# A change to a kernel

A Trainium2 kernel in Tile for eight cores. Each change is traced through the code before it is run; then its result is given, and at the end why.

## The inputs

From the reference program:

~~~python
D_MODEL = 1024
BATCH = 1
SEQ = 256
DEPTH = 2
HEAD_DIM = 64
CONV_CH = D_MODEL // 4
FOX_HEADS = (D_MODEL // 4) // HEAD_DIM
DIL_HEADS = (D_MODEL // 2) // HEAD_DIM
FOX_W = FOX_HEADS * HEAD_DIM
DIL_W = DIL_HEADS * HEAD_DIM
CONV_K = 31
DIL_CONFIGS = ((128, 1), (512, 4), (2048, 16))
BLK = 128
ROPE_THETA = 10000.0
D_FF = 2816
ALPHA = (2 * DEPTH) ** 0.25
BETA = (8 * DEPTH) ** -0.25
LN_EPS = 1e-5
FORGET_BIAS_CENTER = 3.0
IN_WIDTHS = (CONV_CH, CONV_CH, FOX_W, FOX_W, FOX_W, FOX_HEADS, DIL_W, DIL_W, DIL_W)
IN_COLS = sum(IN_WIDTHS)
SPLIT_POINTS = tuple(int(v) for v in np.cumsum(IN_WIDTHS)[:-1])
kernel_name = "hymba_style_conv_fox_dilated_deepnorm"
_drawn_inputs = setup_float32
def setup_float32(seed: int = 0) -> dict:
    key = jax.random.key(0)
    ks = jax.random.split(key, 12)
    f32 = jnp.float32
    x = jax.random.normal(ks[0], (BATCH, SEQ, D_MODEL), f32)
    w_in = jax.random.normal(ks[1], (DEPTH, D_MODEL, IN_COLS), f32) * D_MODEL ** -0.5
    w_o = jax.random.normal(ks[2], (DEPTH, D_MODEL, D_MODEL), f32) * (D_MODEL ** -0.5) * BETA
    forget_bias = FORGET_BIAS_CENTER + 0.5 * jax.random.normal(ks[3], (DEPTH, FOX_HEADS), f32)
    conv_w = jax.random.normal(ks[4], (DEPTH, CONV_K, CONV_CH), f32) * CONV_K ** -0.5
    conv_b = 0.02 * jax.random.normal(ks[5], (DEPTH, CONV_CH), f32)
    conv_ln_g = 1.0 + 0.02 * jax.random.normal(ks[6], (DEPTH, CONV_CH), f32)
    conv_ln_b = 0.02 * jax.random.normal(ks[7], (DEPTH, CONV_CH), f32)
    ffn_w_in = jax.random.normal(ks[8], (DEPTH, 2, D_MODEL, 2 * D_FF), f32) * D_MODEL ** -0.5
    ffn_w_out = jax.random.normal(ks[9], (DEPTH, 2, D_FF, D_MODEL), f32) * (D_FF ** -0.5) * BETA
    ln_g = 1.0 + 0.02 * jax.random.normal(ks[10], (DEPTH, 3, D_MODEL), f32)
    ln_b = 0.02 * jax.random.normal(ks[11], (DEPTH, 3, D_MODEL), f32)
    return {"x": x, "w_in": w_in, "w_o": w_o, "forget_bias": forget_bias,
            "conv_w": conv_w, "conv_b": conv_b, "conv_ln_g": conv_ln_g,
            "conv_ln_b": conv_ln_b, "ffn_w_in": ffn_w_in, "ffn_w_out": ffn_w_out,
            "ln_g": ln_g, "ln_b": ln_b}
def setup_float32(seed=0):
    import zlib
    import numpy as np
    out = dict(_drawn_inputs(seed))
    spreads = {}
    factors = {'conv_b': 8.0, 'conv_ln_g': 22.221, 'conv_ln_b': 22.446, 'forget_bias': 26.488}
    for name, (base, spread) in spreads.items():
        noise = np.random.default_rng([zlib.crc32(name.encode()), seed]).standard_normal(out[name].shape)
        drawn = base * np.exp(spread * noise) if base else spread * noise
        out[name] = __import__('jax').numpy.asarray(drawn.astype(out[name].dtype))
    for name, factor in factors.items():
        out[name] = (out[name] * factor).astype(out[name].dtype)
    return out
def setup_inputs():
    return {k: jnp.asarray(v).astype(jnp.bfloat16) for k, v in setup_float32(0).items()}
~~~

## The kernel

This version passes the check below.

~~~python
import math
import numpy as np
import ml_dtypes
import concourse.bass as bass
from concourse import mybir
BF = mybir.dt.bfloat16
F32 = mybir.dt.float32
ALU = mybir.AluOpType
AF = mybir.ActivationFunctionType
AX = mybir.AxisListType.X
GROUPS = [list(range(8))]
P = 128
D = 1024
C = 8
SEQ = 256
DEPTH = 2
DFF = 2816
FS = DFF // 8
MT = 3
NT = 16
ALPHA = (2 * DEPTH) ** 0.25
EPS = 1e-5
NEG = -1.0e30
GMIN = -40.0
KC = 31
def input_shard_spec():
    eight = ("core_a", "core_b", "hbm")
    return {
        "ffn_w_out": (None, None, eight, None),
        "forget_bias": (None, ("core_a", "core_b")),
    }
def _bf_consts():
    ident = np.eye(P)
    rt = np.arange(P)
    sel = (rt[:, None] % NT == np.arange(NT)[None, :]).astype(np.float64)
    ones_d = np.full((P, P), 1.0 / D)
    ones_c = np.full((P, P), 1.0 / 256)
    cols = [ident, sel, 0.5 * sel, ones_d, ones_c]
    for half in range(2):
        q = half * P + np.arange(P)[:, None]
        k = np.arange((half + 1) * P)[None, :]
        dist = q - k
        cnt = ((dist >= 0) & (dist <= 128)).astype(int)
        cnt = cnt + ((dist >= 0) & (dist % 4 == 0)) + ((dist >= 0) & (dist % 16 == 0))
        lg = np.where(cnt > 0, np.log(np.maximum(cnt, 1)), NEG)
        hi = lg.astype(ml_dtypes.bfloat16).astype(np.float64)
        lo = np.where(cnt > 0, lg - hi, 0.0)
        causal = np.where(dist >= 0, 0.0, NEG)
        cols += [hi, causal, lo]
    return np.concatenate(cols, axis=1).astype(ml_dtypes.bfloat16)
def _f32_consts():
    inv = 1.0 / (10000.0 ** (np.arange(0, 64, 2, dtype=np.float32) / 64.0))
    ang = np.arange(SEQ, dtype=np.float32)[None, :] * np.concatenate([inv, inv])[:, None].astype(np.float32)
    cos, sin = np.cos(ang), np.sin(ang)
    sin = np.concatenate([-sin[:32], sin[32:]], axis=0)
    cos2 = np.concatenate([cos / 8.0, cos], axis=0)
    sin2 = np.concatenate([sin / 8.0, sin], axis=0)
    j = np.arange(P)
    tri = np.where(j[:, None] <= j[None, :], -1.0, 0.0)
    negones = np.full((P, P), -1.0)
    return np.concatenate([cos2, sin2, tri, negones], axis=1).astype(np.float32)
def kernel(tc, ins, outs):
    nc = tc.nc
    x, out = ins["x"], outs[0]
    pid = nc.partition_id()
    bfc = _bf_consts()
    f32c = _f32_consts()
    bf_dram = nc.inline_tensor(bfc, name="bf_consts")
    f32_dram = nc.inline_tensor(f32c, name="f32_consts")
    from contextlib import ExitStack
    with ExitStack() as st:
        wp = st.enter_context(tc.sbuf_pool(name="weights", bufs=1))
        sb = st.enter_context(tc.sbuf_pool(name="work", bufs=2))
        ps_big = st.enter_context(tc.psum_pool(name="psbig", bufs=4))
        ps_part = st.enter_context(tc.psum_pool(name="pspart", bufs=2))
        ps_ln = st.enter_context(tc.psum_pool(name="psln", bufs=2))
        xs = wp.tile([P, 2, D], BF, name="xs")
        cb = wp.tile([P, bfc.shape[1]], BF, name="cb")
        nc.sync.dma_start(out=xs[:, 0, :], in_=x[0, 0:P, :])
        nc.sync.dma_start(out=cb[:], in_=bf_dram[:, :])
        nc.sync.dma_start(out=xs[:, 1, :], in_=x[0, P:2 * P, :])
        wi, wo = [], []
        def load_ffn(i, pieces):
            l, k = divmod(i, 2)
            t = wp.tile([P, C, 2, MT * P], BF, name=f"wi{i}")
            o = wp.tile([P, MT, D], BF, name=f"wo{i}")
            nc.gpsimd.memset(t[:, :, :, FS:], 0.0)
            nc.gpsimd.memset(o[96:P, 2, :], 0.0)
            src = ins["ffn_w_in"][l, k].rearrange("(c p) f -> p c f", p=P)
            step = C // pieces
            for g in range(2):
                for c0 in range(0, C, step):
                    nc.sync.dma_start(
                        out=t[:, c0:c0 + step, g, 0:FS],
                        in_=src[:, c0:c0 + step, bass.ds(pid * FS + g * DFF, FS)],
                    )
            osrc = ins["ffn_w_out"][l, k]
            nc.sync.dma_start(out=o[:, 0:2, :], in_=osrc[0:2 * P, :].rearrange("(m p) f -> p m f", p=P))
            nc.sync.dma_start(out=o[0:96, 2, :], in_=osrc[2 * P:FS, :])
            wi.append(t)
            wo.append(o)
        NV = 97
        wm, wcv, woa, woy, fbias = [], [], [], [], []
        def load_mixer(l):
            t = wp.tile([P, C, 384 + NV], BF, name=f"wm{l}")
            src = ins["w_in"][l].rearrange("(c p) f -> p c f", p=P)
            head = pid // 2
            segs = [
                (0, 1284 + pid * 64, 64),
                (64, 1796 + pid * 64, 64),
                (256, 512 + head * 64, 64),
                (320, 768 + head * 64, 64),
                (384, 2308 + pid * 64, 64),
                (448, 1024 + pid * 32, 32),
                (480, 1280 + head, 1),
            ]
            for dst, off, n in segs:
                nc.sync.dma_start(out=t[:, :, dst:dst + n], in_=src[:, :, bass.ds(off, n)])
            for b in (0, 64):
                nc.gpsimd.tensor_copy(t[:, :, 128 + b:128 + b + 32], t[:, :, b + 32:b + 64])
                nc.gpsimd.tensor_copy(t[:, :, 128 + b + 32:128 + b + 64], t[:, :, b:b + 32])
            cv = wp.tile([P, C, 512], BF, name=f"wcv{l}")
            nc.sync.dma_start(out=cv[:], in_=src[:, :, 0:512])
            a = wp.tile([P, 2, D], BF, name=f"woa{l}")
            nc.sync.dma_start(out=a[:], in_=ins["w_o"][l, 0:256, :].rearrange("(c p) f -> p c f", p=P))
            y = wp.tile([96, D], BF, name=f"woy{l}")
            nc.sync.dma_start(out=y[0:64, :], in_=ins["w_o"][l, bass.ds(512 + pid * 64, 64), :])
            nc.sync.dma_start(out=y[64:96, :], in_=ins["w_o"][l, bass.ds(256 + pid * 32, 32), :])
            fb = wp.tile([P, 1], BF, name=f"fb{l}")
            nc.sync.dma_start(out=fb[:], in_=ins["forget_bias"][l, :].partition_broadcast(P))
            wm.append(t); wcv.append(cv); woa.append(a); woy.append(y); fbias.append(fb)
        load_ffn(0, 2)
        prow = wp.tile([P, P], BF, name="prow")
        crow = wp.tile([P, P], BF, name="crow")
        nc.vector.memset(prow[:], 0.0)
        nc.vector.memset(crow[:], 0.0)
        nc.scalar.dma_start(out=prow[0:48, :], in_=ins["ln_g"].rearrange("l i (c p) -> (l i c) p", p=P))
        nc.scalar.dma_start(out=prow[48:96, :], in_=ins["ln_b"].rearrange("l i (c p) -> (l i c) p", p=P))
        for n, nm in enumerate(("conv_b", "conv_ln_g", "conv_ln_b")):
            nc.scalar.dma_start(out=prow[96 + 4 * n:100 + 4 * n, :], in_=ins[nm].rearrange("l (c p) -> (l c) p", p=P))
        nc.scalar.dma_start(out=crow[0:124, :], in_=ins["conv_w"].rearrange("l k (c p) -> (l k c) p", p=P))
        cf = wp.tile([P, f32c.shape[1]], F32, name="cf")
        nc.scalar.dma_start(out=cf[:], in_=f32_dram[:, :])
        load_mixer(0)
        load_ffn(1, 1)
        load_ffn(2, 1)
        load_mixer(1)
        load_ffn(3, 1)
        off = 0
        def cbs(n):
            nonlocal off
            v = cb[:, off:off + n]
            off += n
            return v
        ident = cbs(P)
        sel1, selh = cbs(NT), cbs(NT)
        ones_d, ones_c = cbs(P), cbs(P)
        mask_hi, mask_lo = [], []
        for half in range(2):
            w = (half + 1) * P
            mask_hi.append(cbs(2 * w).rearrange("p (h k) -> p h k", h=2))
            mask_lo.append(cbs(w))
        cos_t, sin_t = cf[:, 0:SEQ], cf[:, SEQ:2 * SEQ]
        tri2 = cf[:, 2 * SEQ:2 * SEQ + 2 * P]
        nc.scalar.preload_act_table_set("natural_log_exp_and_others")
        epst = wp.tile([P, 1], F32, name="epst")
        nc.vector.memset(epst[:], EPS)
        one1 = wp.tile([P, 1], F32, name="one1")
        nc.vector.memset(one1[:], 1.0)
        par_ps = ps_big.tile([P, 2, P], BF, name="par_ps", tag="big")
        nc.tensor.transpose(par_ps[:, 0, :], prow[:], ident)
        nc.tensor.transpose(par_ps[:, 1, :], crow[:], ident)
        par = wp.tile([P, P], F32, name="par")
        nc.vector.tensor_copy(par[:], par_ps[:, 0, :])
        cwt = wp.tile([P, DEPTH, 2, KC], BF, name="cwt")
        nc.vector.tensor_copy(
            cwt[:].rearrange("p l c k -> p l k c"),
            par_ps[:, 1, 0:124].rearrange("p (l k c) -> p l k c", l=DEPTH, c=2),
        )
        def ln_par(s):
            return par[:, s * C:(s + 1) * C], par[:, 48 + s * C:48 + (s + 1) * C]
        def bc_in(ap, n):
            return ap.unsqueeze(2).broadcast_to([P, ap.shape[1], n])
        def bc_out(ap, n):
            return ap.unsqueeze(1).broadcast_to([P, n, ap.shape[1]])
        def stats_to(v_mean, v_sq, tagp):
            mean = sb.tile([P, NT], F32, name="mean", tag=tagp + "mean")
            nc.vector.tensor_copy(mean[:], v_mean)
            var = sb.tile([P, NT], F32, name="var", tag=tagp + "var")
            nc.vector.tensor_tensor(var[:], v_mean, mean[:], op=ALU.mult)
            nc.vector.tensor_tensor(var[:], v_sq, var[:], op=ALU.subtract)
            nc.scalar.activation(var[:], var[:], AF.Ln, bias=epst[:])
            rstd = sb.tile([P, NT], F32, name="rstd", tag=tagp + "rstd")
            nc.scalar.activation(rstd[:], var[:], AF.Exp, scale=-0.5)
            return mean, rstd
        def layer_norm_half(s, h, rec, sel, hn_old, y_ps=None):
            first = y_ps is None
            if first:
                y_ps = ps_ln.tile([P, C, NT], F32, name="y_ps", tag="ln")
            for c in range(C):
                nc.tensor.matmul(
                    y_ps[:, c, :], lhsT=rec[:, c * P:(c + 1) * P], rhs=sel,
                    start=first and c == 0, stop=c == C - 1, skip_group_check=True,
                )
            y = sb.tile([P, C, NT], F32, name="y", tag="y")
            nc.vector.scalar_tensor_tensor(y[:], hn_old, ALPHA, y_ps[:], op0=ALU.mult, op1=ALU.add)
            yy = sb.tile([P, 2, C, NT], BF, name="yy", tag="yy")
            nc.scalar.activation(yy[:, 1], y[:], AF.Square)
            nc.vector.tensor_copy(yy[:, 0], y[:])
            st_ps = ps_ln.tile([P, 2, NT], F32, name="st_ps", tag="ln")
            for c in range(C):
                nc.tensor.matmul(st_ps[:], lhsT=ones_d, rhs=yy[:, :, c, :], start=c == 0, stop=c == C - 1)
            mean, rstd = stats_to(st_ps[:, 0, :], st_ps[:, 1, :], "l")
            g, b = ln_par(s)
            nc.vector.tensor_tensor(y[:], y[:], bc_out(mean[:], C), op=ALU.subtract)
            nc.vector.tensor_tensor(y[:], y[:], bc_in(g, NT), op=ALU.mult)
            nc.vector.tensor_tensor(y[:], y[:], bc_out(rstd[:], C), op=ALU.mult)
            hn = sb.tile([P, C, NT], BF, name="hn", tag=f"hn{h}")
            nc.vector.tensor_tensor(hn[:], y[:], bc_in(b, NT), op=ALU.add)
            return hn
        def all_gather(hn, h):
            hT = sb.tile([P, 10, C, NT], BF, name="hT", tag=f"hT{h}")
            nc.vector.memset(hT[:, 0:2], 0.0)
            dst = hT[:, 2:10].rearrange("p s c t -> p s (c t)")
            with tc.collective(replica_groups=GROUPS, shared_outs=[dst], sems=1, stream=f"s{h}") as cc:
                inc = cc.remote_dma_broadcast_einops(
                    dst, hn[:].rearrange("p c t -> p (c t)"), remote_sem=cc.sems[0], repeat="R p f -> S p R f")
                cc.wait_inc(cc.sems[0], inc, acquire=[dst])
            return hT
        def exchange(part, h):
            rec = sb.tile([P, D], BF, name="rec", tag=f"rec{h}")
            with tc.collective(replica_groups=GROUPS, shared_outs=[rec[:]], sems=1, stream=f"s{h}") as cc:
                inc = cc.remote_dma_broadcast_einops(
                    rec[:], part[:], remote_sem=cc.sems[0], rearrange="R (S t) f -> S (R t) f")
                cc.wait_inc(cc.sems[0], inc, acquire=[rec[:]])
            return rec
        def project_out(lhs, rhs, h):
            part = sb.tile([P, D], BF, name="part", tag=f"part{h}")
            n = len(lhs)
            for d in range(2):
                pp = ps_part.tile([P, 512], F32, name="pp", tag="part")
                for m in range(n):
                    nc.tensor.matmul(pp[:], lhsT=lhs[m], rhs=rhs[m][:, d * 512:(d + 1) * 512],
                                     start=m == 0, stop=m == n - 1)
                nc.scalar.copy(part[:, d * 512:d * 512 + 256], pp[:, 0:256])
                nc.vector.tensor_copy(part[:, d * 512 + 256:(d + 1) * 512], pp[:, 256:512])
            return part
        def sigmoid_clamped(gcl, n, tagp):
            e = sb.tile([P, n], F32, name="e", tag=tagp + "e")
            nc.scalar.activation(e[:], gcl, AF.Exp, scale=-1.0)
            nc.scalar.activation(e[:], e[:], AF.Ln, bias=one1[:])
            nc.scalar.activation(e[:], e[:], AF.Exp, scale=-1.0)
            return e
        def ffn(i, hT, h):
            gp = ps_big.tile([P, MT, P], F32, name="gp", tag="big")
            gcl = sb.tile([P, MT, P], F32, name="gcl", tag="gcl")
            sl = sb.tile([P, MT, P], F32, name="sl", tag="sl")
            for m in range(MT):
                for c in range(C):
                    nc.tensor.matmul(gp[:, m, :], lhsT=wi[i][:, c, 0, m * P:(m + 1) * P], rhs=hT[:, 2:10, c, :],
                                     start=c == 0, stop=c == C - 1)
                nc.vector.tensor_scalar_max(gcl[:, m, :], gp[:, m, :], GMIN)
                e = sigmoid_clamped(gcl[:, m, :], P, "f")
                nc.vector.tensor_tensor(sl[:, m, :], gcl[:, m, :], e[:], op=ALU.mult)
            up = ps_big.tile([P, MT, P], F32, name="up", tag="big")
            act = sb.tile([P, MT, P], BF, name="act", tag="act")
            for m in range(MT):
                for c in range(C):
                    nc.tensor.matmul(up[:, m, :], lhsT=wi[i][:, c, 1, m * P:(m + 1) * P], rhs=hT[:, 2:10, c, :],
                                     start=c == 0, stop=c == C - 1)
                nc.vector.tensor_tensor(act[:, m, :], sl[:, m, :], up[:, m, :], op=ALU.mult)
            return project_out([act[:, m, :] for m in range(MT)], [wo[i][:, m, :] for m in range(MT)], h)
        keep = {}
        def conv_path(l, hT, h):
            xw = sb.tile([P, 3, C, NT], BF, name="xw", tag="xw")
            nc.vector.tensor_copy(xw[:], hT[:, bass.ds(pid, 3)])
            cp = ps_big.tile([P, 4, 48], F32, name="cp", tag="big")
            for m in (2, 3, 0, 1):
                for c in range(C):
                    nc.tensor.matmul(cp[:, m, :], lhsT=wcv[l][:, c, m * P:(m + 1) * P], rhs=xw[:, :, c, :],
                                     start=c == 0, stop=c == C - 1)
            gcl = sb.tile([P, 96], F32, name="cgcl", tag="cgcl")
            nc.vector.tensor_scalar_max(gcl[:], cp[:, 2:4, :].rearrange("p m t -> p (m t)"), GMIN)
            sg = sigmoid_clamped(gcl[:], 96, "c")
            u = sb.tile([P, 2, 48], BF, name="u", tag="u")
            nc.vector.tensor_tensor(u[:], cp[:, 0:2, :], sg[:].rearrange("p (m t) -> p m t", m=2), op=ALU.mult)
            cy = sb.tile([P, 2, NT], F32, name="cy", tag="cy")
            prod = sb.tile([P, 2, NT, KC], BF, name="prod", tag="prod", bufs=1)
            for m in range(2):
                base = u[:, m, 2:48]
                win = bass.AP(base.tensor, base.offset, [list(base.ap[0]), [1, NT], [1, KC]])
                nc.vector.tensor_tensor(prod[:, m], win, bc_out(cwt[:, l, m, :], NT), op=ALU.mult)
            nc.vector.tensor_reduce(cy[:], prod[:], axis=AX, op=ALU.add)
            cpar = lambda k: par[:, 96 + 4 * k + 2 * l:96 + 4 * k + 2 * l + 2]
            nc.vector.tensor_tensor(cy[:], cy[:], bc_in(cpar(0), NT), op=ALU.add)
            cyy = sb.tile([P, 2, 2, NT], BF, name="cyy", tag="cyy")
            nc.scalar.activation(cyy[:, 1], cy[:], AF.Square)
            nc.vector.tensor_copy(cyy[:, 0], cy[:])
            cst = ps_ln.tile([P, 2, NT], F32, name="cst", tag="ln")
            for m in range(2):
                nc.tensor.matmul(cst[:], lhsT=ones_c, rhs=cyy[:, :, m, :], start=m == 0, stop=m == 1)
            mean, rstd = stats_to(cst[:, 0, :], cst[:, 1, :], "c")
            nc.vector.tensor_tensor(cy[:], cy[:], bc_out(mean[:], 2), op=ALU.subtract)
            nc.vector.tensor_tensor(cy[:], cy[:], bc_in(cpar(1), NT), op=ALU.mult)
            nc.vector.tensor_tensor(cy[:], cy[:], bc_out(rstd[:], 2), op=ALU.mult)
            nc.vector.tensor_tensor(cy[:], cy[:], bc_in(cpar(2), NT), op=ALU.add)
            ccl = sb.tile([P, 2, NT], F32, name="ccl", tag="ccl")
            nc.vector.tensor_scalar_max(ccl[:], cy[:], GMIN)
            sg2 = sigmoid_clamped(ccl[:].rearrange("p m t -> p (m t)"), 2 * NT, "d")
            ya = sb.tile([P, 2, NT], BF, name="ya", tag="ya")
            nc.vector.tensor_tensor(ya[:], ccl[:], sg2[:].rearrange("p (m t) -> p m t", m=2), op=ALU.mult)
            y_ps = ps_ln.tile([P, C, NT], F32, name="y_psm", tag="ln")
            for c in range(C):
                for m in range(2):
                    nc.tensor.matmul(y_ps[:, c, :], lhsT=woa[l][:, m, c * P:(c + 1) * P], rhs=ya[:, m, :],
                                     start=c == 0 and m == 0, stop=False, skip_group_check=True)
            return y_ps
        def attention(l, hT, h):
            kb = h + 1
            if h == 0:
                keep["kT"] = sb.tile([64, 2, 2 * P], BF, name="kT", tag="kT")
                keep["v"] = [sb.tile([P, 96], BF, name=f"v{i}", tag=f"v{i}") for i in range(2)]
                keep["lf"] = [sb.tile([P, P], F32, name=f"lf{i}", tag=f"lf{i}") for i in range(2)]
            kT, vt, lf = keep["kT"], keep["v"], keep["lf"]
            w = wm[l]
            tok = slice(h * P, (h + 1) * P)
            pv = ps_big.tile([P, NV], F32, name="pv", tag="big")
            hC = sb.tile([P, C, 8, NT], BF, name="hC", tag="hC")
            nc.vector.tensor_copy(hC[:].rearrange("p c s t -> p s c t"), hT[:, 2:10])
            for c in range(C):
                nc.tensor.matmul(pv[:], lhsT=hC[:, c].rearrange("p s t -> p (s t)"), rhs=w[:, c, 384:384 + NV], start=c == 0, stop=c == C - 1)
            fx = sb.tile([P, 1], F32, name="fx", tag="fx")
            fa = sb.tile([P, 1], F32, name="fa", tag="fa")
            nc.vector.tensor_tensor(fx[:], pv[:, 96:97], fbias[l][:], op=ALU.add)
            nc.vector.scalar_tensor_tensor(fa[:], fx[:], -1.0, fx[:], op0=ALU.mult, op1=ALU.min)
            nc.scalar.activation(fa[:], fa[:], AF.Exp)
            nc.scalar.activation(fa[:], fa[:], AF.Ln, bias=one1[:])
            nc.vector.tensor_scalar_min(fx[:], fx[:], 0.0)
            nc.vector.tensor_scalar(lf[h][:], fx[:].broadcast_to([P, P]), fa[:], None, op0=ALU.subtract)
            nc.scalar.copy(vt[h][:], pv[:, 0:96])
            pq = ps_big.tile([P, 3, P], F32, name="pq", tag="big")
            for m in range(3):
                for c in range(C):
                    nc.tensor.matmul(pq[:, m, :], lhsT=w[:, c, m * P:(m + 1) * P], rhs=hT[:, 2:10, c, :],
                                     start=c == 0, stop=c == C - 1)
            t1 = sb.tile([P, P], F32, name="t1", tag="t1")
            t2 = sb.tile([P, P], F32, name="t2", tag="t2")
            nc.vector.tensor_tensor(t1[:], pq[:, 0, :], cos_t[:, tok], op=ALU.mult)
            nc.vector.tensor_tensor(t2[:], pq[:, 1, :], sin_t[:, tok], op=ALU.mult)
            qT = sb.tile([64, 2, P], BF, name="qT", tag="qT")
            nc.vector.tensor_tensor(qT[:, 0, :], t1[0:64, :], t2[0:64, :], op=ALU.add)
            nc.vector.tensor_tensor(kT[:, 0, tok], t1[64:P, :], t2[64:P, :], op=ALU.add)
            nc.scalar.mul(qT[:, 1, :], pq[0:64, 2, :], 0.125)
            nc.scalar.copy(kT[:, 1, tok], pq[64:P, 2, :])
            nk = kb * P
            sp = ps_big.tile([P, 2, nk], F32, name="sp", tag="big")
            nc.tensor.matmul(sp[:], lhsT=ident, rhs=mask_hi[h], start=True, stop=False, skip_group_check=True)
            nc.tensor.matmul(sp[:, 0, :], lhsT=ident, rhs=mask_lo[h], start=False, stop=False, skip_group_check=True)
            nc.tensor.matmul(sp[:, 1, :], lhsT=lf[0][:], rhs=tri2[:, 0:nk], start=False, stop=False, skip_group_check=True)
            if h == 1:
                nc.tensor.matmul(sp[:, 1, P:2 * P], lhsT=lf[1][:], rhs=tri2[:, 0:P], start=False, stop=False, skip_group_check=True)
            for a in (1, 0):
                nc.tensor.matmul(sp[:, a, :], lhsT=qT[:, a, :], rhs=kT[:, a, 0:nk], start=False, stop=a == 0, skip_group_check=True)
            nmx = sb.tile([P, 2], F32, name="nmx", tag="nmx")
            nc.vector.tensor_reduce(nmx[:], sp[:], axis=AX, op=ALU.max, negate=True)
            pe = sb.tile([P, 2, nk], F32, name="pe", tag="pe", bufs=1)
            den = sb.tile([P, 2], F32, name="den", tag="den")
            pn = sb.tile([P, 2, nk], BF, name="pn", tag="pn")
            for a in range(2):
                nc.scalar.activation(pe[:, a, :], sp[:, a, :], AF.Exp, bias=nmx[:, a:a + 1], accum_out=den[:, a:a + 1])
                nc.vector.reciprocal(den[:, a:a + 1], den[:, a:a + 1])
                nc.vector.tensor_scalar(pn[:, a, :], pe[:, a, :], den[:, a:a + 1], None, op0=ALU.mult)
            tp = ps_big.tile([P, 2, kb, P], BF, name="tp", tag="big")
            pt = sb.tile([P, 2, kb, P], BF, name="pt", tag="pt")
            for a in range(2):
                for b in range(kb):
                    nc.tensor.transpose(tp[:, a, b, :], pn[:, a, b * P:(b + 1) * P], ident)
                nc.vector.tensor_copy(pt[:, a], tp[:, a])
            yp = ps_big.tile([96, P], F32, name="yp", tag="big")
            for a, (r0, r1) in enumerate(((0, 64), (64, 96))):
                for b in range(kb):
                    nc.tensor.matmul(yp[r0:r1, :], lhsT=vt[b][:, r0:r1], rhs=pt[:, a, b, :], start=b == 0, stop=b == kb - 1,
                                     skip_group_check=True)
            yT = sb.tile([96, P], BF, name="yT", tag="yT")
            nc.scalar.copy(yT[:], yp[:])
            return project_out([yT[:]], [woy[l][:]], h)
        hT, hn = [None, None], [None, None]
        for h in range(2):
            tp = ps_big.tile([P, C, P], BF, name="xtp", tag="big")
            for c in range(C):
                nc.tensor.transpose(tp[:, c, :], xs[:, h, c * P:(c + 1) * P], ident)
            t = sb.tile([P, 10, C, NT], BF, name="hT", tag=f"hT{h}")
            for k, eng in ((0, nc.vector.tensor_copy), (1, nc.scalar.copy)):
                eng(t[:, 2:10, 4 * k:4 * k + 4, :].rearrange("p s c t -> p c s t"),
                    tp[:, 4 * k:4 * k + 4, :].rearrange("p c (s t) -> p c s t", t=NT))
            hT[h] = t
            o = sb.tile([P, C, NT], BF, name="hn", tag=f"hn{h}")
            nc.vector.tensor_copy(o[:], t[:, bass.ds(pid + 2, 1)].rearrange("p s c t -> p (s c) t"))
            hn[h] = o
        for l in range(DEPTH):
            for s in range(3):
                cur = list(hT)
                for h in range(2):
                    y_ps = None
                    if s == 1:
                        if h == 1:
                            nc.vector.tensor_copy(cur[1][:, 0:2], cur[0][:, 8:10])
                        part = attention(l, cur[h], h)
                        y_ps = conv_path(l, cur[h], h)
                    else:
                        part = ffn(2 * l + s // 2, cur[h], h)
                    rec = exchange(part, h)
                    hn[h] = layer_norm_half(3 * l + s, h, rec, sel1 if s == 1 else selh, hn[h][:], y_ps)
                    if not (l == DEPTH - 1 and s == 2):
                        hT[h] = all_gather(hn[h], h)
        for h in range(2):
            fp = ps_big.tile([NT, C, P], BF, name="fp", tag="big")
            for c in range(C):
                nc.tensor.transpose(fp[:, c, :], hn[h][:, c, :], ident)
            fo = sb.tile([NT, D], BF, name="fo", tag=f"fo{h}")
            nc.vector.tensor_copy(fo[:, 0:512], fp[:, 0:4, :].rearrange("p c t -> p (c t)"))
            nc.scalar.copy(fo[:, 512:1024], fp[:, 4:8, :].rearrange("p c t -> p (c t)"))
            fin = sb.tile([P, D], BF, name="fin", tag=f"fin{h}")
            with tc.collective(replica_groups=GROUPS, shared_outs=[fin[:]], sems=1, stream=f"s{h}") as cc:
                inc = cc.remote_dma_broadcast_einops(fin[:], fo[:], remote_sem=cc.sems[0], repeat="R t f -> S (R t) f")
                cc.wait_inc(cc.sems[0], inc, acquire=[fin[:]])
            nc.sync.dma_start(out=out[0, h * P:(h + 1) * P, :], in_=fin[:])
~~~

## The check

Each version is built for the chip and then run in the instruction-level simulator with its race detector on. The run must end, and the outputs must be finite and agree with the reference within bounds. A version can fail by a data race, a semaphore race, a deadlock, NaN or inf, wrong values, a read of memory that it has not written, or a refusal by the build. The simulator fills memory that was never written with NaN and refuses most reads of bytes that still belong to an earlier tile. Tile gives a tile its slot at its first write; tiles of one tag take their slots in the order in which the code first writes them, while other ready work may be reordered; a deadlock over slots is found when the kernel is built. The race detector takes semaphore waits and drains, with what follows from them, as order. Queue order serves between TensorE's matmuls and transposes, except in the row-tile case below; on another engine it does not order a compute instruction's write after an earlier compute instruction's read, whatever the distance. It also counts as data races, when nothing orders them, two engines on one PSUM bank and 32-partition quadrant, reads included; two matmuls from different row tiles of one tiling mode into one bank and quadrant; and two Pool instructions in which different Q7 cores both read or both write the same 16 partitions, the cores being counted from each operand's start partition. A wait on an engine's compute instruction covers its earlier compute instructions. Most reads of SBUF or PSUM bytes last written under another tensor's name are refused, padding included.

## Change 1, to the kernel above

~~~diff
--- before.py
+++ after.py
@@ -23,6 +23,7 @@
 NEG = -1.0e30
 GMIN = -40.0
 KC = 31
+RELEASE = [2, 2, 4, 4, 3, 3, 3, 3, 6, 6, 0, 0]
 def input_shard_spec():
     eight = ("core_a", "core_b", "hbm")
     return {
@@ -71,81 +72,110 @@
     with ExitStack() as st:
         wp = st.enter_context(tc.sbuf_pool(name="weights", bufs=1))
         sb = st.enter_context(tc.sbuf_pool(name="work", bufs=2))
+        fw = st.enter_context(tc.sbuf_pool(name="ffnw", bufs=3))
         ps_big = st.enter_context(tc.psum_pool(name="psbig", bufs=4))
         ps_part = st.enter_context(tc.psum_pool(name="pspart", bufs=2))
         ps_ln = st.enter_context(tc.psum_pool(name="psln", bufs=2))
         xs = wp.tile([P, 2, D], BF, name="xs")
         cb = wp.tile([P, bfc.shape[1]], BF, name="cb")
-        nc.sync.dma_start(out=xs[:, 0, :], in_=x[0, 0:P, :])
-        nc.sync.dma_start(out=cb[:], in_=bf_dram[:, :])
-        nc.sync.dma_start(out=xs[:, 1, :], in_=x[0, P:2 * P, :])
-        wi, wo = [], []
-        def load_ffn(i, pieces):
+        cf = wp.tile([P, f32c.shape[1]], F32, name="cf")
+        prow = wp.tile([P, P], BF, name="prow")
+        crow = wp.tile([P, P], BF, name="crow")
+        nc.vector.memset(prow[:], 0.0)
+        nc.vector.memset(crow[:], 0.0)
+        SYNC = mybir.DependencyInfo(mybir.DependencyClass.Sync, mybir.DependencyReason.DATA)
+        chain = []
+        def bulk(out, in_, depth=0, after=None):
+            d = nc.sync.dma_start(out=out, in_=in_)
+            if depth and len(chain) >= depth:
+                tc.add_manual_dep(d.ins, chain[-depth].ins.name, SYNC, reason="bulk load depth")
+            if after is not None:
+                tc.add_manual_dep(d.ins, after.ins.name, SYNC, reason="bulk load gate")
+            chain.append(d)
+            return d
+        wi, wo = [None] * 4, [None] * 4
+        def ffn_pieces(i, pieces):
             l, k = divmod(i, 2)
-            t = wp.tile([P, C, 2, MT * P], BF, name=f"wi{i}")
-            o = wp.tile([P, MT, D], BF, name=f"wo{i}")
-            nc.gpsimd.memset(t[:, :, :, FS:], 0.0)
-            nc.gpsimd.memset(o[96:P, 2, :], 0.0)
+            t = fw.tile([P, C, 2, MT * P], BF, name=f"wi{i}", tag="wi")
+            o = fw.tile([P, MT, D], BF, name=f"wo{i}", tag="wo")
+            wi[i], wo[i] = t, o
+            nc.vector.memset(t[:, :, :, FS:], 0.0)
+            nc.vector.memset(o[96:P, 2, :], 0.0)
             src = ins["ffn_w_in"][l, k].rearrange("(c p) f -> p c f", p=P)
             step = C // pieces
+            res = []
             for g in range(2):
                 for c0 in range(0, C, step):
-                    nc.sync.dma_start(
-                        out=t[:, c0:c0 + step, g, 0:FS],
-                        in_=src[:, c0:c0 + step, bass.ds(pid * FS + g * DFF, FS)],
-                    )
+                    res.append((t[:, c0:c0 + step, g, 0:FS],
+                                src[:, c0:c0 + step, bass.ds(pid * FS + g * DFF, FS)]))
             osrc = ins["ffn_w_out"][l, k]
-            nc.sync.dma_start(out=o[:, 0:2, :], in_=osrc[0:2 * P, :].rearrange("(m p) f -> p m f", p=P))
-            nc.sync.dma_start(out=o[0:96, 2, :], in_=osrc[2 * P:FS, :])
-            wi.append(t)
-            wo.append(o)
+            for m in range(2):
+                res.append((o[:, m, :], osrc[m * P:(m + 1) * P, :]))
+            res.append((o[0:96, 2, :], osrc[2 * P:FS, :]))
+            return res
         NV = 97
         wm, wcv, woa, woy, fbias = [], [], [], [], []
-        def load_mixer(l):
+        def mixer_pieces(l):
             t = wp.tile([P, C, 384 + NV], BF, name=f"wm{l}")
             src = ins["w_in"][l].rearrange("(c p) f -> p c f", p=P)
             head = pid // 2
             segs = [
+                (480, 1280 + head, 1),
+                (384, 2308 + pid * 64, 64),
+                (448, 1024 + pid * 32, 32),
                 (0, 1284 + pid * 64, 64),
                 (64, 1796 + pid * 64, 64),
                 (256, 512 + head * 64, 64),
                 (320, 768 + head * 64, 64),
-                (384, 2308 + pid * 64, 64),
-                (448, 1024 + pid * 32, 32),
-                (480, 1280 + head, 1),
             ]
-            for dst, off, n in segs:
-                nc.sync.dma_start(out=t[:, :, dst:dst + n], in_=src[:, :, bass.ds(off, n)])
+            res = [(t[:, :, dst:dst + n], src[:, :, bass.ds(off, n)]) for dst, off, n in segs]
+            cv = wp.tile([P, C, 512], BF, name=f"wcv{l}")
+            for c0 in (0, 4):
+                res.append((cv[:, c0:c0 + 4], src[:, c0:c0 + 4, 0:512]))
+            y = wp.tile([96, D], BF, name=f"woy{l}")
+            res.append((y[0:64, :], ins["w_o"][l, bass.ds(512 + pid * 64, 64), :]))
+            res.append((y[64:96, :], ins["w_o"][l, bass.ds(256 + pid * 32, 32), :]))
+            a = wp.tile([P, 2, D], BF, name=f"woa{l}")
+            for c in range(2):
+                res.append((a[:, c, :], ins["w_o"][l, c * P:(c + 1) * P, :]))
+            wm.append(t); wcv.append(cv); woa.append(a); woy.append(y)
+            return res
+        def mixer_rot(l):
+            t = wm[l]
             for b in (0, 64):
-                nc.gpsimd.tensor_copy(t[:, :, 128 + b:128 + b + 32], t[:, :, b + 32:b + 64])
-                nc.gpsimd.tensor_copy(t[:, :, 128 + b + 32:128 + b + 64], t[:, :, b:b + 32])
-            cv = wp.tile([P, C, 512], BF, name=f"wcv{l}")
-            nc.sync.dma_start(out=cv[:], in_=src[:, :, 0:512])
-            a = wp.tile([P, 2, D], BF, name=f"woa{l}")
-            nc.sync.dma_start(out=a[:], in_=ins["w_o"][l, 0:256, :].rearrange("(c p) f -> p c f", p=P))
-            y = wp.tile([96, D], BF, name=f"woy{l}")
-            nc.sync.dma_start(out=y[0:64, :], in_=ins["w_o"][l, bass.ds(512 + pid * 64, 64), :])
-            nc.sync.dma_start(out=y[64:96, :], in_=ins["w_o"][l, bass.ds(256 + pid * 32, 32), :])
-            fb = wp.tile([P, 1], BF, name=f"fb{l}")
-            nc.sync.dma_start(out=fb[:], in_=ins["forget_bias"][l, :].partition_broadcast(P))
-            wm.append(t); wcv.append(cv); woa.append(a); woy.append(y); fbias.append(fb)
-        load_ffn(0, 2)
-        prow = wp.tile([P, P], BF, name="prow")
-        crow = wp.tile([P, P], BF, name="crow")
-        nc.vector.memset(prow[:], 0.0)
-        nc.vector.memset(crow[:], 0.0)
+                nc.vector.tensor_copy(t[:, :, 128 + b:128 + b + 32], t[:, :, b + 32:b + 64])
+                nc.vector.tensor_copy(t[:, :, 128 + b + 32:128 + b + 64], t[:, :, b:b + 32])
+        NB0 = P + 2 * NT
+        bulk(cb[:, 0:NB0], bf_dram[:, 0:NB0])
+        bulk(xs[:, 0, :], x[0, 0:P, :])
+        f0 = ffn_pieces(0, 2)
+        for pc in f0[0:2]:
+            bulk(*pc)
+        bulk(xs[:, 1, :], x[0, P:2 * P, :])
+        for pc in f0[2:]:
+            bulk(*pc)
         nc.scalar.dma_start(out=prow[0:48, :], in_=ins["ln_g"].rearrange("l i (c p) -> (l i c) p", p=P))
         nc.scalar.dma_start(out=prow[48:96, :], in_=ins["ln_b"].rearrange("l i (c p) -> (l i c) p", p=P))
         for n, nm in enumerate(("conv_b", "conv_ln_g", "conv_ln_b")):
             nc.scalar.dma_start(out=prow[96 + 4 * n:100 + 4 * n, :], in_=ins[nm].rearrange("l (c p) -> (l c) p", p=P))
         nc.scalar.dma_start(out=crow[0:124, :], in_=ins["conv_w"].rearrange("l k (c p) -> (l k c) p", p=P))
-        cf = wp.tile([P, f32c.shape[1]], F32, name="cf")
-        nc.scalar.dma_start(out=cf[:], in_=f32_dram[:, :])
-        load_mixer(0)
-        load_ffn(1, 1)
-        load_ffn(2, 1)
-        load_mixer(1)
-        load_ffn(3, 1)
+        bulk(cb[:, NB0:], bf_dram[:, NB0:], 2)
+        for l in range(DEPTH):
+            fb = wp.tile([P, 1], BF, name=f"fb{l}")
+            nc.scalar.dma_start(out=fb[:], in_=ins["forget_bias"][l, :].partition_broadcast(P))
+            fbias.append(fb)
+        for k, pc in enumerate(mixer_pieces(0)):
+            bulk(*pc, 2)
+            if k == 6:
+                bulk(cf[:], f32_dram[:, :], 2)
+        pending = ffn_pieces(1, 2) + ffn_pieces(2, 2)
+        later = [lambda: mixer_pieces(1), lambda: ffn_pieces(3, 2)]
+        def release(n, after):
+            for _ in range(n):
+                if not pending and later:
+                    pending.extend(later.pop(0)())
+                if pending:
+                    bulk(*pending.pop(0), 2, after)
         off = 0
         def cbs(n):
             nonlocal off
@@ -203,7 +233,8 @@
                     start=first and c == 0, stop=c == C - 1, skip_group_check=True,
                 )
             y = sb.tile([P, C, NT], F32, name="y", tag="y")
-            nc.vector.scalar_tensor_tensor(y[:], hn_old, ALPHA, y_ps[:], op0=ALU.mult, op1=ALU.add)
+            gate = nc.vector.scalar_tensor_tensor(y[:], hn_old, ALPHA, y_ps[:], op0=ALU.mult, op1=ALU.add)
+            release(RELEASE[s * 2 + h], gate)
             yy = sb.tile([P, 2, C, NT], BF, name="yy", tag="yy")
             nc.scalar.activation(yy[:, 1], y[:], AF.Square)
             nc.vector.tensor_copy(yy[:, 0], y[:])
@@ -219,20 +250,20 @@
             nc.vector.tensor_tensor(hn[:], y[:], bc_in(b, NT), op=ALU.add)
             return hn
         def all_gather(hn, h):
-            hT = sb.tile([P, 10, C, NT], BF, name="hT", tag=f"hT{h}")
-            nc.vector.memset(hT[:, 0:2], 0.0)
+            hT = hT_buf[h][turn["hT"][h] % 2]
+            turn["hT"][h] += 1
             dst = hT[:, 2:10].rearrange("p s c t -> p s (c t)")
-            with tc.collective(replica_groups=GROUPS, shared_outs=[dst], sems=1, stream=f"s{h}") as cc:
-                inc = cc.remote_dma_broadcast_einops(
-                    dst, hn[:].rearrange("p c t -> p (c t)"), remote_sem=cc.sems[0], repeat="R p f -> S p R f")
-                cc.wait_inc(cc.sems[0], inc, acquire=[dst])
+            sem = sems.pop()
+            inc = cc.remote_dma_broadcast_einops(
+                dst, hn[:].rearrange("p c t -> p (c t)"), remote_sem=sem, repeat="R p f -> S p R f")
+            cc.wait_inc(sem, inc, acquire=[dst])
             return hT
         def exchange(part, h):
-            rec = sb.tile([P, D], BF, name="rec", tag=f"rec{h}")
-            with tc.collective(replica_groups=GROUPS, shared_outs=[rec[:]], sems=1, stream=f"s{h}") as cc:
-                inc = cc.remote_dma_broadcast_einops(
-                    rec[:], part[:], remote_sem=cc.sems[0], rearrange="R (S t) f -> S (R t) f")
-                cc.wait_inc(cc.sems[0], inc, acquire=[rec[:]])
+            rec = rec_buf[h][turn["rec"][h] % 2]
+            turn["rec"][h] += 1
+            sem = sems.pop()
+            inc = cc.remote_dma_broadcast_einops(rec[:], part[:], remote_sem=sem, rearrange="R (S t) f -> S (R t) f")
+            cc.wait_inc(sem, inc, acquire=[rec[:]])
             return rec
         def project_out(lhs, rhs, h):
             part = sb.tile([P, D], BF, name="part", tag=f"part{h}")
@@ -384,12 +415,18 @@
             yT = sb.tile([96, P], BF, name="yT", tag="yT")
             nc.scalar.copy(yT[:], yp[:])
             return project_out([yT[:]], [woy[l][:]], h)
+        hT_buf = [[wp.tile([P, 10, C, NT], BF, name=f"hT{h}{k}") for k in range(2)] for h in range(2)]
+        rec_buf = [[wp.tile([P, D], BF, name=f"rec{h}{k}") for k in range(2)] for h in range(2)]
+        fin_buf = [wp.tile([P, D], BF, name=f"fin{h}") for h in range(2)]
+        turn = {"hT": [0, 0], "rec": [0, 0]}
+        for k in range(2):
+            nc.vector.memset(hT_buf[0][k][:, 0:2], 0.0)
         hT, hn = [None, None], [None, None]
         for h in range(2):
             tp = ps_big.tile([P, C, P], BF, name="xtp", tag="big")
             for c in range(C):
                 nc.tensor.transpose(tp[:, c, :], xs[:, h, c * P:(c + 1) * P], ident)
-            t = sb.tile([P, 10, C, NT], BF, name="hT", tag=f"hT{h}")
+            t = wp.tile([P, 10, C, NT], BF, name=f"hTx{h}")
             for k, eng in ((0, nc.vector.tensor_copy), (1, nc.scalar.copy)):
                 eng(t[:, 2:10, 4 * k:4 * k + 4, :].rearrange("p s c t -> p c s t"),
                     tp[:, 4 * k:4 * k + 4, :].rearrange("p c (s t) -> p c s t", t=NT))
@@ -397,31 +434,36 @@
             o = sb.tile([P, C, NT], BF, name="hn", tag=f"hn{h}")
             nc.vector.tensor_copy(o[:], t[:, bass.ds(pid + 2, 1)].rearrange("p s c t -> p (s c) t"))
             hn[h] = o
-        for l in range(DEPTH):
-            for s in range(3):
-                cur = list(hT)
-                for h in range(2):
-                    y_ps = None
-                    if s == 1:
-                        if h == 1:
-                            nc.vector.tensor_copy(cur[1][:, 0:2], cur[0][:, 8:10])
-                        part = attention(l, cur[h], h)
-                        y_ps = conv_path(l, cur[h], h)
-                    else:
-                        part = ffn(2 * l + s // 2, cur[h], h)
-                    rec = exchange(part, h)
-                    hn[h] = layer_norm_half(3 * l + s, h, rec, sel1 if s == 1 else selh, hn[h][:], y_ps)
-                    if not (l == DEPTH - 1 and s == 2):
-                        hT[h] = all_gather(hn[h], h)
-        for h in range(2):
-            fp = ps_big.tile([NT, C, P], BF, name="fp", tag="big")
-            for c in range(C):
-                nc.tensor.transpose(fp[:, c, :], hn[h][:, c, :], ident)
-            fo = sb.tile([NT, D], BF, name="fo", tag=f"fo{h}")
-            nc.vector.tensor_copy(fo[:, 0:512], fp[:, 0:4, :].rearrange("p c t -> p (c t)"))
-            nc.scalar.copy(fo[:, 512:1024], fp[:, 4:8, :].rearrange("p c t -> p (c t)"))
-            fin = sb.tile([P, D], BF, name="fin", tag=f"fin{h}")
-            with tc.collective(replica_groups=GROUPS, shared_outs=[fin[:]], sems=1, stream=f"s{h}") as cc:
-                inc = cc.remote_dma_broadcast_einops(fin[:], fo[:], remote_sem=cc.sems[0], repeat="R t f -> S (R t) f")
-                cc.wait_inc(cc.sems[0], inc, acquire=[fin[:]])
-            nc.sync.dma_start(out=out[0, h * P:(h + 1) * P, :], in_=fin[:])
+        shared = [t[:] for grp in (hT_buf, rec_buf) for pair in grp for t in pair] + [t[:] for t in fin_buf]
+        NSEM = 26
+        with tc.collective(replica_groups=GROUPS, shared_outs=shared, sems=NSEM) as cc:
+            sems = list(cc.sems)[::-1]
+            for l in range(DEPTH):
+                for s in range(3):
+                    cur = list(hT)
+                    for h in range(2):
+                        y_ps = None
+                        if s == 1:
+                            if h == 0:
+                                mixer_rot(l)
+                            else:
+                                nc.vector.tensor_copy(cur[1][:, 0:2], cur[0][:, 8:10])
+                            part = attention(l, cur[h], h)
+                            y_ps = conv_path(l, cur[h], h)
+                        else:
+                            part = ffn(2 * l + s // 2, cur[h], h)
+                        rec = exchange(part, h)
+                        hn[h] = layer_norm_half(3 * l + s, h, rec, sel1 if s == 1 else selh, hn[h][:], y_ps)
+                        if not (l == DEPTH - 1 and s == 2):
+                            hT[h] = all_gather(hn[h], h)
+            for h in range(2):
+                fp = ps_big.tile([NT, C, P], BF, name="fp", tag="big")
+                for c in range(C):
+                    nc.tensor.transpose(fp[:, c, :], hn[h][:, c, :], ident)
+                fo = sb.tile([NT, D], BF, name="fo", tag=f"fo{h}")
+                nc.vector.tensor_copy(fo[:, 0:512], fp[:, 0:4, :].rearrange("p c t -> p (c t)"))
+                nc.scalar.copy(fo[:, 512:1024], fp[:, 4:8, :].rearrange("p c t -> p (c t)"))
+                sem = sems.pop()
+                inc = cc.remote_dma_broadcast_einops(fin_buf[h][:], fo[:], remote_sem=sem, repeat="R t f -> S (R t) f")
+                cc.wait_inc(sem, inc, acquire=[fin_buf[h][:]])
+                nc.sync.dma_start(out=out[0, h * P:(h + 1) * P, :], in_=fin_buf[h][:])
~~~

### Trace

1. The diff in order.
- `RELEASE` is a new twelve-entry list.
- Pool `fw` (bufs=3) holds tags `wi` and `wo`.
- `cb`, `cf`, `prow`, `crow` are created or loaded in a new order; `bulk` adds depth and gate dependencies.
- `load_ffn` becomes `ffn_pieces`, returning (out, in) pairs; its memsets move to VectorE.
- `load_mixer` becomes `mixer_pieces` and `mixer_rot`; rotations move to VectorE.
- Prologue: ffn 0 and mixer 0 load at once. ffn 1 and 2 go to `pending`; mixer 1 and ffn 3 go to `later`.
- `layer_norm_half` calls `release(RELEASE[s * 2 + h], gate)`.
- `all_gather` and `exchange` use fixed pairs `hT_buf`, `rec_buf` and a popped semaphore.
- `hTx{h}` holds the first transposed input; `hT_buf[0][k][:, 0:2]` is zeroed once.
- One collective with 26 semaphores wraps the loop and the final gather.

2. Constants. `NB0 = P + 2 * NT` = 160. `cbs` cuts ident 128, sel1 16, selh 16, so 160 is the edge before `ones_d`. The remaining columns come in through `bulk(cb[:, NB0:], ...)`, emitted before any read of `ones_d` or the masks. `cf` is loaded at k == 6 of mixer 0, before `tri2` or `cos_t` is used. Both halves of each tile have a writer.

3. Semaphore count. Six steps by two halves give 12 exchanges. Five steps by two halves give 10 gathers. The end adds 2. That makes 24 pops from 26, each semaphore used once and popped in the same code order on every core. No wait can be met by another transfer's increments.

4. Is a `rec` buffer overwritten by a peer while still being read? Core A sends exchange n+1 of half h after computing from gather n, which needs core B's `hn` of step n. B's `hn` comes after the matmuls `lhsT=rec[:, c * P:(c + 1) * P]` of step n. Reads of `rec` n are therefore finished before any peer can send n+1, and two buffers leave further distance.

5. The same question for `hT`. Slot n%2 is rewritten by gather n+2, which A sends after receiving B's exchange n+2. B's part n+2 needs gather n+1, which needs B's `hn` n+1, and that follows both attention and `conv_path` reading gather n. One reader lies outside that chain: `nc.vector.tensor_copy(cur[1][:, 0:2], cur[0][:, 8:10])` reads half 0's buffer from half 1's code. It precedes the step-2 half-0 `project_out` copies on VectorE in code order, and the exchange waits on those copies. Such a wait covers the engine's earlier instructions. The scheduler may reorder ready work, but the copy is ready a whole exchange and gather earlier. This leaves a small residual doubt.

6. Halo bytes `hT[:, 0:2]`. Gather 0 goes to buffer 0, read at layer 0 s=1; gather 3 goes to buffer 1, read at layer 1 s=1. For half 0 both buffers are zeroed by `for k in range(2)`. For half 1 the copy writes them before `conv_path`. Remote writes go only to 2:10. These bytes always have a writer. `shared` includes `t[:]` with the halo; how the builder treats the unacquired part is not printed.

7. Slots of `fw`. `wi0`, `wi1`, `wi2` take three slots by their memsets in the prologue. `wi3` is first written when `ffn_pieces(3, 2)` is called, which cannot be before `pending` has lost 14 + 13 pieces. `wi0`'s last read is in step 0, so slot 0 is free by then. Gate and depth dependencies point to instructions earlier in the code, so they form no cycle among themselves.

8. SBUF. `fw` uses 3 × (12288 + 6144) bytes against four such sets before, a saving of 18432. The persistent buffers replace double-buffered tiles of similar size: 10240 + 5120 + 8192 + 4096 = 27648 against 10240 + 8192 + 8192 = 26624. Space shrinks overall.

9. VectorE takes `memset(o[96:P, 2, :], 0.0)`, starting at partition 96, and the rotations on all 128 partitions, SBUF to SBUF. The rotation source and destination columns are disjoint, and each operand starts at partition 0. These are legal.

10. Are all pieces emitted before their readers? Pieces per ffn: g has 2 values, `range(0, 8, 4)` has 2, giving 4, plus 2 plus 1, so 7. Per mixer: 7 segs + 2 for `wcv` + 2 for `woy` + 2 for `woa`, so 13. Cumulative releases at the end of each step: step 0, 2+2 = 4; step 1, 4+4 gives 12; step 2, 3+3 gives 18; step 3, 3+3 gives 24; step 4, 6+6 gives 36.
- Step 2 reads ffn 1: 7 needed, 12 emitted. Good.
- Step 3 reads ffn 2: 14 needed, 18 emitted. Good.
- Step 4 reads mixer 1: 14 + 13 = 27 needed, 24 emitted. Three are missing.

11. Does anything else emit them? `release` adds at most one `bulk` per trip, and refilling from `later` happens in the same trip, so a refill costs no trip and gives no extra. No other line pops `pending`. The release of step 4 half 0 is in `layer_norm_half`, after `attention(l, cur[h], h)` and `conv_path`. So 24 stands.

12. Which pieces are absent? Mixer pieces 0..9 are emitted: seven segs, two halves of `cv`, and `y[0:64, :]`. Absent are `y[64:96, :]`, `a[:, 0, :]` and `a[:, 1, :]`. At layer 1, s=1, h=0, `mixer_rot(1)` finds `wm[1]` loaded. Then `project_out([yT[:]], [woy[l][:]], h)` uses all 96 rows of `woy[1]` as the moving operand. Rows 64 to 95 have never been written under that name. `conv_path` then reads `woa[l][:, m, ...]` with no write at all before it in the code.

13. Can dependency tracking repair this? Tracking follows code order, so the later loads are writes after a read and must wait for those matmuls. The gate `scalar_tensor_tensor` itself consumes `y_ps`, built from `woa`. The data cannot arrive in time on any schedule. A tile read before its first write has no slot yet, so for `woa[1]` the complaint may come at the build, still as a read of something never written. A slot deadlock is the alternative wording.

14. Step 5 before this: after the 24th piece, ffn 3 needs 34 pieces and step 4 brings 36, so the step-5 weights would be in place. Only mixer 1 falls short.

15. Weighing. The cross-core buffer reuse closes through the exchange and gather chain, with a slight doubt over the halo copy. The shortfall of three pieces is certain on every schedule and is met at layer 1's attention and convolution. The forecast is a read of never-written memory, in `woy1` rows 64 to 95 and all of `woa1`.

Verdict before the run: it reads memory that it has not written, or goes out of bounds (chance of passing: 3 in 100).

### Result

The version read memory that it had not written, or went out of bounds.

~~~text
concourse.bass_interp.WorkerFailure: Worker process crashed during simulation: 1 (exit code 1), 2 (exit code 1), 3 (exit code 1), 4 (exit code 1), 6 (exit code 1), 7 (exit code 1), 8 (exit code 1)
Worker 1 raised RuntimeError: Attempt to read data for sbuf tensor woy1_1061 (id: 146) accessed memory that's partially uninitialized
(The other workers' errors are in this exception's `raised`, and on stderr.)
~~~

## Trying a fix

Steps 10 to 12 found it: `woy1_1061` in the message is `woy1`, read by layer 1's `project_out` with 24 pieces released and 27 needed. Rows 64 to 95 are piece 25; both `woa1` pieces follow. `RELEASE` must give three more by step 3.

~~~diff
--- before.py
+++ after.py
@@ -24,5 +24,5 @@
 GMIN = -40.0
 KC = 31
-RELEASE = [2, 2, 4, 4, 3, 3, 3, 3, 6, 6, 0, 0]
+RELEASE = [2, 2, 4, 4, 3, 3, 5, 4, 6, 6, 0, 0]
 def input_shard_spec():
     eight = ("core_a", "core_b", "hbm")
~~~

The releases now total 27 after step 3, exactly ffn 1, ffn 2 and mixer 1. Step 4 offers 12 for the 7 pieces of ffn 3, whose tiles reuse slots last read in step 0. No tile is added, and gates still point backwards. The remaining risk is a race that the crash hid: the halo copy, or reuse of `hT_buf` and `rec_buf` in the last two steps. The chain described in steps 4 and 5 makes that less likely. Chance of passing: 77 in 100.

The patched version passed the check.

The run confirms the count: with 27 pieces queued by step 3, layer 1 reads only loaded weights. The race that the forecast feared did not show, nor did the reuse of `wi0`'s slot by ffn 3 cause trouble; the patched version was not run on a chip. The patch cures the fault. It gives up only a little spreading: three more `bulk` loads now hang on gates of step 3.

## Why change 1 failed

The rule is that each byte of a tile that a matmul reads needs a writer earlier in the code, because dependencies follow the code's order; it comes from the code and the message. Before the change, `load_mixer(1)` and all four `load_ffn` calls stood before the layer loop, so no count could fall short. On a chip the matmuls would use whatever SBUF holds and give wrong numbers (not run).

The trace in hindsight. The forecast before the first run was right, and for the right cause. Steps 10 and 12 decided it, and both hold. The other numbers recount too: 24 pops of 26 semaphores, 7 and 13 pieces, 34 in all against 36 offered. Step 13 guessed that the unwritten `woa[1]` might be refused at the build, or end as a slot deadlock; the result shows that the build went through and the simulator stopped in the run. The pass of the patched version, which keeps the buffer pairs, settles for the checker the halo doubt of step 5 and the unacquired halo of step 6.

To carry over. When weight loads are split into pieces and issued from a hand-written count per stage, add up the pieces queued before each first reader in code order and compare with the pieces that reader needs, including the last ones in the list.
